# A change to a kernel

A Trainium2 kernel in Tile for eight cores. Each change is traced through the code before it is run; then its result is given, and at the end why.

## The inputs

From the reference program:

~~~python
D_MODEL = 2048
BATCH = 1
SEQ = 512
DEPTH = 1
CHUNK = 64
D_RNN = D_MODEL
LRU_HEADS = 8
LRU_BLOCK = D_RNN // LRU_HEADS
LRU_C = 8.0
CONV_W = 4
D_POOL = D_MODEL // 2
POOL_WINDOWS = (2, 4, 8, 16)
POOL_GROUPS = len(POOL_WINDOWS)
POOL_GW = D_POOL // POOL_GROUPS
N_BRANCH = 2
D_IN = 2 * D_RNN + D_POOL + N_BRANCH * D_MODEL
D_FF = 5632
FFN_CONV_W = 3
N_ADA = 6
EPS = 1e-6
kernel_name = "hybrid_rglru_pool_streaming_trunk"
_drawn_inputs = setup_float32
def setup_float32(seed: int = 0) -> dict:
    key = jax.random.key(0)
    ks = jax.random.split(key, 32)
    L, D = DEPTH, D_MODEL
    f32 = jnp.float32
    def nrm(k, shape, fan_in, mult=1.0):
        return jax.random.normal(k, shape, f32) * (mult * fan_in ** -0.5)
    def small(k, shape, s=0.02):
        return jax.random.normal(k, shape, f32) * s
    u = jax.random.uniform(ks[10], (L, D_RNN), f32, 0.9, 0.999)
    sig = u ** (1.0 / LRU_C)
    lam = jnp.log(sig) - jnp.log1p(-sig)
    return {
        "x": jax.random.normal(ks[0], (BATCH, SEQ, D), f32),
        "c": jax.random.normal(ks[1], (BATCH, D), f32),
        "ada_w": nrm(ks[2], (L, D, N_ADA * D), D, 0.5),
        "ada_b": small(ks[3], (L, N_ADA * D)),
        "norm_mix_g": 1.0 + small(ks[4], (L, D)),
        "w_in": nrm(ks[5], (L, D, D_IN), D),
        "b_in": small(ks[6], (L, D_IN)),
        "conv_w": nrm(ks[7], (L, CONV_W, D_RNN), CONV_W),
        "conv_b": small(ks[8], (L, D_RNN)),
        "lru_wa": nrm(ks[9], (L, LRU_HEADS, LRU_BLOCK, LRU_BLOCK), LRU_BLOCK),
        "lru_ba": small(ks[11], (L, D_RNN)),
        "lru_wx": nrm(ks[12], (L, LRU_HEADS, LRU_BLOCK, LRU_BLOCK), LRU_BLOCK),
        "lru_bx": small(ks[13], (L, D_RNN)),
        "lru_lambda": lam,
        "pool_w": nrm(ks[14], (L, POOL_GROUPS, POOL_GW, POOL_GW), POOL_GW),
        "pool_b": small(ks[15], (L, D_POOL)),
        "pool_scale": 1.0 + small(ks[16], (L, D_POOL), 0.1),
        "proj_a": nrm(ks[17], (L, D_RNN, D), D_RNN),
        "proj_b": nrm(ks[18], (L, D_POOL, D), D_POOL),
        "w_out": nrm(ks[19], (L, D, D), D),
        "norm_ffn_g": 1.0 + small(ks[20], (L, D)),
        "w_up": nrm(ks[21], (L, D, 2 * D_FF), D),
        "ffn_conv_w": nrm(ks[22], (L, FFN_CONV_W, 2 * D_FF), FFN_CONV_W),
        "ffn_conv_b": small(ks[23], (L, 2 * D_FF)),
        "w_down": nrm(ks[24], (L, D_FF, D), D_FF),
        "final_g": 1.0 + small(ks[25], (D,)),
    }
def setup_float32(seed=0):
    import zlib
    import numpy as np
    out = dict(_drawn_inputs(seed))
    spreads = {}
    factors = {'norm_mix_g': 8.0,
     'b_in': 4.934,
     'conv_b': 4.944,
     'lru_wa': 2.674,
     'lru_ba': 45.294,
     'lru_bx': 21.689,
     'pool_b': 22.136,
     'pool_scale': 3.803,
     'norm_ffn_g': 8.0,
     'ffn_conv_b': 8.0,
     'final_g': 2.718}
    for name, (base, spread) in spreads.items():
        noise = np.random.default_rng([zlib.crc32(name.encode()), seed]).standard_normal(out[name].shape)
        drawn = base * np.exp(spread * noise) if base else spread * noise
        out[name] = jnp.asarray(drawn.astype(out[name].dtype))
    for name, factor in factors.items():
        out[name] = (out[name] * factor).astype(out[name].dtype)
    return out
def setup_inputs():
    return {k: jnp.asarray(v).astype(jnp.bfloat16) for k, v in setup_float32(0).items()}
~~~

## The kernel

This version passes the check below.

~~~python
import numpy as np
import ml_dtypes
import concourse.bass as bass
import concourse.tile as tile
from concourse import mybir
AX = ("core_a", "core_b", "hbm")
ACT = mybir.ActivationFunctionType
ALU = mybir.AluOpType
BF = mybir.dt.bfloat16
F32 = mybir.dt.float32
GROUPS = [list(range(8))]
EPS = 1e-6
PE_ = mybir.EngineType.PE
POOL_ = mybir.EngineType.Pool
SP_ = mybir.EngineType.SP
ACT_ = mybir.EngineType.Activation
def input_shard_spec():
    return {
        "conv_w": (None, None, AX),
        "conv_b": (None, AX),
        "lru_wa": (None, AX, None, None),
        "lru_wx": (None, AX, None, None),
        "lru_ba": (None, AX),
        "lru_bx": (None, AX),
        "lru_lambda": (None, AX),
        "proj_a": (None, None, AX),
        "proj_b": (None, None, AX),
        "w_out": (None, None, AX),
        "norm_ffn_g": (None, AX),
        "pool_w": (None, ("core_a", "core_b"), None, "hbm"),
        "pool_b": (None, AX),
        "pool_scale": (None, AX),
        "w_down": (None, AX, None),
    }
def _tables():
    wins = [2, 4, 8, 16]
    pt = np.zeros((8, 128, 24), np.float32)
    for r in range(8):
        w = wins[r // 2]
        for l, lv in enumerate((1, 2, 4, 8)):
            pt[r, :, l] = 1.0 if w > lv else 0.0
        pt[r, :, 4] = 1.0 / w
        for t in range(16):
            pt[r, :, 8 + t] = w / min(t + 1, w)
    sel = np.zeros((128, 8, 128), np.float32)
    for R in range(8):
        for a in range(16):
            for cb in range(8):
                sel[R * 16 + a, cb, a * 8 + cb] = 1.0
    bo = np.zeros((128, 128), np.float32)
    for q in range(128):
        for s in range(128):
            bo[q, s] = 1.0 / 2048 if q // 8 == s // 8 else 0.0
    sel8 = np.zeros((8, 128), np.float32)
    for q in range(128):
        sel8[q % 8, q] = 1.0
    return pt, sel.reshape(128, 1024), bo, sel8
def kernel(tc, ins, outs):
    nc = tc.nc
    out = outs[0]
    pid = nc.partition_id()
    pt_np, sel_np, bo_np, sel8_np = _tables()
    bf = ml_dtypes.bfloat16
    d_pt = nc.inline_tensor(pt_np, name="pooltab")
    d_sel = nc.inline_tensor(sel_np.astype(bf), name="selbig")
    d_bo = nc.inline_tensor(bo_np, name="blockones")
    d_sel8 = nc.inline_tensor(sel8_np, name="sel8")
    d_id = nc.inline_tensor(np.eye(128, dtype=np.float32).astype(bf), name="ident")
    import contextlib
    es = contextlib.ExitStack()
    with es:
        cp = es.enter_context(tc.tile_pool(name="const", bufs=1))
        wp = es.enter_context(tc.tile_pool(name="wts", bufs=1))
        ap_ = es.enter_context(tc.tile_pool(name="acts", bufs=1))
        tp = es.enter_context(tc.tile_pool(name="tmp", bufs=2))
        wq = es.enter_context(tc.tile_pool(name="wq", bufs=9))
        pp = es.enter_context(tc.tile_pool(name="psum", bufs=8, space=bass.MemoryType.PSUM))
        def ps(dt=F32, w=512):
            return pp.tile([128, w], dt, tag="ps", name="ps")
        es.enter_context(tc.manual_schedule(engines={PE_, POOL_, SP_, ACT_}))
        xall = ap_.tile([128, 4, 2048], BF, name="xall", tag="R1")
        xn = [xall[:, t, :] for t in range(4)]
        c16 = cp.tile([16, 128], BF, name="c16")
        nc.sync.dma_start(out=c16[:], in_=ins["c"][0].rearrange("(r p) -> r p", p=128))
        nc.scalar.dma_start(out=xn[0], in_=ins["x"][0, 0:128, :])
        ident = cp.tile([128, 128], BF, name="ident")
        nc.sync.dma_start(out=ident[:], in_=d_id[:, :])
        nc.scalar.dma_start(out=xn[1], in_=ins["x"][0, 128:256, :])
        for t in (2, 3):
            nc.sync.dma_start(out=xn[t], in_=ins["x"][0, t * 128 : (t + 1) * 128, :])
        vg28 = cp.tile([28, 128], BF, name="vg28")
        nc.scalar.dma_start(out=vg28[0:16, :], in_=ins["norm_mix_g"][0].rearrange("(r p) -> r p", p=128))
        nc.scalar.dma_start(
            out=vg28[16:28, :],
            in_=ins["ada_b"][0].rearrange("(s c) -> s c", s=6)[:, bass.ds(pid * 256, 256)].rearrange("s (r p) -> s r p", p=128),
        )
        adav = ins["ada_w"][0].rearrange("(j p) (s c) -> p j s c", p=128, s=6)
        ada = {}
        def hold(dst, src):
            nc.vector.tensor_copy(dst, src)
        def ada_load(sg, split=1, gate=None, pool=None):
            t = (pool or wq).tile([128, 16, 256], BF, name=f"ada{sg}", tag="w8" if pool is None else "R0")
            q = 16 // split
            if gate is not None:
                hold(t[0:1, 0, 0:1], gate)
            for i in range(split):
                nc.sync.dma_start(
                    out=t[:, i * q : (i + 1) * q, :], in_=adav[:, i * q : (i + 1) * q, sg, bass.ds(pid * 256, 256)]
                )
            ada[sg] = t
        ada_load(1, 2)
        ada_load(0, 2)
        v2a = cp.tile([21, 128], BF, name="v2a")
        v2b = cp.tile([8, 128], BF, name="v2b")
        v3 = cp.tile([64, 128], BF, name="v3")
        nc.vector.memset(v3[:], 0.0)
        def rows(v2, eng, r0, n, src):
            eng.dma_start(out=v2[r0 : r0 + n, :], in_=src.rearrange("(r p) -> r p", p=128))
        b_in = ins["b_in"][0]
        nc.gpsimd.dma_start(out=v2a[0:8, :], in_=ins["conv_w"][0].rearrange("k (r p) -> (k r) p", p=128))
        rows(v2a, nc.gpsimd, 8, 2, ins["conv_b"][0])
        nc.gpsimd.dma_start(
            out=v2a[16:20, :],
            in_=b_in[0:4096].rearrange("(s c) -> s c", s=2)[:, bass.ds(pid * 256, 256)].rearrange("s (r p) -> s r p", p=128),
        )
        rows(v2a, nc.gpsimd, 20, 1, b_in[bass.ds(pid * 128 + 4096, 128)])
        rows(v2a, nc.gpsimd, 10, 2, ins["lru_ba"][0])
        rows(v2a, nc.gpsimd, 12, 2, ins["lru_bx"][0])
        rows(v2a, nc.gpsimd, 14, 2, ins["lru_lambda"][0])
        w_in = ins["w_in"][0].rearrange("(j p) c -> p j c", p=128)
        def wload(name, src, ncol, split=1, gate=None):
            t = wq.tile([128, 16, ncol], BF, name=name, tag="w8") if ncol == 256 else ap_.tile([128, 16, ncol], BF, name=name, tag="X")
            q = 16 // split
            for i in range(split):
                if gate is not None and i == split - 1:
                    hold(t[0:1, i * q, 0:1], gate)
                nc.sync.dma_start(out=t[:, i * q : (i + 1) * q, :], in_=src[:, i * q : (i + 1) * q, :])
            return t
        ones8 = cp.tile([8, 128], F32, name="ones8")
        nc.vector.memset(ones8[:], 1.0 / 2048)
        epst = cp.tile([128, 1], F32, name="epst")
        nc.vector.memset(epst[:], EPS)
        onesb = cp.tile([128, 1], BF, name="onesb")
        nc.vector.memset(onesb[:], 1.0)
        cact = cp.tile([16, 128], BF, name="cact")
        nc.scalar.activation(cact[:], c16[:], ACT.Silu)
        identf = cp.tile([128, 128], F32, name="identf")
        nc.vector.tensor_copy(identf[:], ident[:])
        pst = ps(BF)
        nc.tensor.transpose(pst[:, 0:16], cact[:], ident[0:16, 0:16])
        cT = cp.tile([128, 16], BF, name="cT")
        nc.vector.tensor_copy(cT[:], pst[:, 0:16])
        vg = cp.tile([128, 28], F32, name="vg")
        nc.tensor.transpose(pst[:, 16:44], vg28[:], ident[0:28, 0:28])
        nc.vector.tensor_copy(vg[:], pst[:, 16:44])
        hT = ap_.tile([128, 16, 512], BF, name="hT", tag="H")
        sst_ = []
        jnk = ap_.tile([128, 2, 2048], BF, name="jnk", tag="PT")
        def xnorm(t):
            junk = jnk[:, t % 2, :]
            ss = tp.tile([128, 1], F32, name="ssx", bufs=4)
            if t < 2:
                nc.vector.tensor_tensor_reduce(
                    out=junk, in0=xn[t], in1=xn[t], scale=1.0 / 2048, scalar=0.0, op0=ALU.mult, op1=ALU.add, accum_out=ss[:]
                )
            else:
                nc.scalar.activation(junk, xn[t], ACT.Square, scale=float(2048 ** -0.5), accum_out=ss[:])
            sst_.append(ss)
        def xnorm2(t):
            ss = sst_[t]
            rr = tp.tile([128, 1], F32, name="rrx")
            nc.scalar.activation(rr[:], ss[:], ACT.Sqrt, bias=epst[:])
            nc.vector.reciprocal(rr[:], rr[:])
            nc.vector.tensor_scalar(out=xn[t], in0=xn[t], scalar1=rr[:], scalar2=None, op0=ALU.mult)
        def xtrans(t):
            for q in range(4):
                p = ps(BF)
                for i in range(4):
                    j = q * 4 + i
                    nc.tensor.transpose(p[:, i * 128 : (i + 1) * 128], xn[t][:, j * 128 : (j + 1) * 128], ident[:])
                dst = hT[:, q * 4 : q * 4 + 4, t * 128 : (t + 1) * 128]
                src = p[:].rearrange("p (i f) -> p i f", i=4)
                if t >= 2 and q % 2:
                    nc.scalar.copy(dst, src)
                else:
                    nc.vector.tensor_copy(dst, src)
        xnorm(0)
        xnorm2(0)
        xnorm(1)
        xnorm2(1)
        xnorm(2)
        xnorm2(2)
        xnorm(3)
        xnorm2(3)
        xtrans(0)
        xtrans(1)
        def matvec(sg, dst):
            wt = ada[sg]
            p = [ps(), ps()]
            for j in range(16):
                for m in range(2):
                    nc.tensor.matmul(
                        p[m][:, 0:1], lhsT=wt[:, j, m * 128 : (m + 1) * 128], rhs=cT[:, j : j + 1],
                        start=(j == 0), stop=(j == 15),
                    )
            for m in range(2):
                nc.vector.tensor_add(dst[:, m : m + 1], p[m][:, 0:1], vg[:, 16 + 2 * sg + m : 17 + 2 * sg + m])
        modo = cp.tile([128, 6, 2], F32, name="modo")
        matvec(1, modo[:, 0, :])
        xtrans(2)
        matvec(0, modo[:, 1, :])
        xtrans(3)
        modall = ap_.tile([128, 8, 2, 2], F32, name="modall")
        with tc.collective(replica_groups=GROUPS, shared_outs=[modall[:]], sems=1) as cc:
            sm = cc.sems
            inc = cc.remote_dma_broadcast_einops(modall[:], modo[:, 0:2, :], remote_sem=sm[0], repeat="R p s m -> S p R s m")
            cc.wait_inc(sm[0], inc, acquire=[modall[:]])
        nc.gpsimd.dma_start(
            out=v2b[0:4, :],
            in_=b_in[5120:9216].rearrange("(s c) -> s c", s=2)[:, bass.ds(pid * 256, 256)].rearrange("s (r p) -> s r p", p=128),
        )
        rows(v2b, nc.gpsimd, 4, 2, ins["norm_ffn_g"][0])
        rows(v2b, nc.gpsimd, 6, 1, ins["pool_b"][0])
        rows(v2b, nc.gpsimd, 7, 1, ins["pool_scale"][0])
        pwo = wp.tile([128, 2, 128], BF, name="pwo")
        nc.gpsimd.dma_start(out=pwo[:], in_=ins["pool_w"][0, 0].rearrange("(j p) c -> p j c", p=128))
        xo = ap_.tile([128, 4, 256], BF, name="xo", tag="S0")
        nc.gpsimd.dma_start(
            out=xo[:], in_=ins["x"][0].rearrange("(t p) c -> p t c", p=128)[:, :, bass.ds(pid * 256, 256)]
        )
        fcw, fcb = ins["ffn_conv_w"][0], ins["ffn_conv_b"][0].rearrange("(k c) -> k c", k=1)
        for k0, src in ((0, fcw), (3, fcb)):
            nk = src.shape[0]
            for base, off in ((0, 0), (20, 5632)):
                nc.gpsimd.dma_start(
                    out=v3[base + k0 * 5 : base + (k0 + nk) * 5, :],
                    in_=src[:, bass.ds(pid * 704 + off, 640)].rearrange("k (r p) -> k r p", p=128),
                )
            nc.gpsimd.dma_start(
                out=v3[40 + k0 : 40 + k0 + nk, :].rearrange("k (h c) -> k h c", h=2),
                in_=src.rearrange("k (h c) -> k h c", h=2)[:, :, bass.ds(pid * 704 + 640, 64)],
            )
        selbig = cp.tile([128, 8, 128], BF, name="selbig")
        nc.gpsimd.dma_start(out=selbig[:], in_=d_sel[:, :].rearrange("p (c q) -> p c q", c=8))
        bo = cp.tile([128, 128], F32, name="bo")
        nc.gpsimd.dma_start(out=bo[:], in_=d_bo[:, :])
        sel8 = cp.tile([8, 128], F32, name="sel8")
        nc.gpsimd.dma_start(out=sel8[:], in_=d_sel8[:, :])
        fg8 = cp.tile([8, 256], BF, name="fg8")
        nc.gpsimd.dma_start(out=fg8[:], in_=ins["final_g"].rearrange("(r p) -> r p", p=256))
        w_xr = wload("w_xr", w_in[:, :, bass.ds(pid * 256, 256)], 256, split=2, gate=modo[0:1, 1, 0:1])
        wa = wp.tile([128, 2, 256], BF, name="wa")
        nc.sync.dma_start(out=wa[:], in_=ins["lru_wa"][0, 0].rearrange("(j p) c -> p j c", p=128))
        wx = wp.tile([128, 2, 256], BF, name="wx")
        nc.sync.dma_start(out=wx[:], in_=ins["lru_wx"][0, 0].rearrange("(j p) c -> p j c", p=128))
        pooltab = cp.tile([128, 24], F32, name="pooltab")
        nc.sync.dma_start(out=pooltab[:], in_=d_pt[bass.ds(pid, 1), :, :].rearrange("o p f -> (o p) f"))
        w_pl = wload("w_pl", w_in[:, :, bass.ds(pid * 128 + 4096, 128)], 128)
        w_g = wload("w_g", w_in[:, :, bass.ds(pid * 256 + 2048, 256)], 256)
        gs1 = cp.tile([128, 8, 2], F32, name="gs1")
        nc.vector.scalar_tensor_tensor(
            out=gs1[:], in0=modall[:, :, 0, :], scalar=1.0, in1=vg[:, 0:16].rearrange("p (r m) -> p r m", m=2),
            op0=ALU.add, op1=ALU.mult,
        )
        sh1 = modall[:, :, 1, :]
        for j in range(16):
            g1, b1 = gs1[:, j // 2, j % 2 : j % 2 + 1], sh1[:, j // 2, j % 2 : j % 2 + 1]
            if j in (9, 12, 15):
                nc.scalar.activation(hT[:, j, :], hT[:, j, :], ACT.Identity, bias=b1, scale=g1)
            else:
                nc.vector.tensor_scalar(out=hT[:, j, :], in0=hT[:, j, :], scalar1=g1, scalar2=b1, op0=ALU.mult, op1=ALU.add)
        def zt(wt, m):
            p = ps()
            for j in range(16):
                nc.tensor.matmul(
                    p[:], lhsT=wt[:, j, m * 128 : (m + 1) * 128], rhs=hT[:, j, :], start=(j == 0), stop=(j == 15)
                )
            return p
        pv = ps(BF)
        nc.tensor.transpose(pv[:, 0:21], v2a[:], ident[0:21, 0:21])
        va = cp.tile([128, 21], F32, name="va")
        nc.vector.tensor_copy(va[:], pv[:, 0:21])
        vb = cp.tile([128, 8], F32, name="vb")
        wuv = ins["w_up"][0].rearrange("(j p) c -> p j c", p=128)
        w_up = []
        def wup_load(i, gate=None):
            nj = 3 if i < 5 else 1
            t = wq.tile([128, 3, 1408], BF, name=f"w_up{i}", tag="w8")
            if gate is not None:
                hold(t[0:1, 0, 0:1], gate)
            for d0, s0, n in ((0, 0, 704), (768, 5632, 640), (704, 5632 + 640, 64)):
                nc.sync.dma_start(
                    out=t[:, 0:nj, d0 : d0 + n],
                    in_=wuv[:, i * 3 : i * 3 + nj, bass.ds(pid * 704 + s0, n)],
                )
            w_up.append(t)
        xrb = ap_.tile([128, 2, 512], BF, name="xrb", tag="S1")
        def xconv(m):
            p = zt(w_xr, m)
            xs = tp.tile([128, 515], F32, name="xs", tag="g2", bufs=10)
            nc.vector.memset(xs[:, 0:3], 0.0)
            nc.scalar.activation(xs[:, 3:515], p[:], ACT.Identity, bias=va[:, 16 + m : 17 + m])
            xr = tp.tile([128, 512], F32, name="xr", tag="g2", bufs=10)
            nc.vector.tensor_scalar(
                out=xr[:], in0=xs[:, 3:515], scalar1=va[:, 6 + m : 7 + m], scalar2=va[:, 8 + m : 9 + m],
                op0=ALU.mult, op1=ALU.add,
            )
            for k in (2, 1, 0):
                dst = xrb[:, m, :] if k == 0 else xr[:]
                nc.vector.scalar_tensor_tensor(
                    out=dst, in0=xs[:, k : k + 512], scalar=va[:, 2 * k + m : 1 + 2 * k + m], in1=xr[:],
                    op0=ALU.mult, op1=ALU.add,
                )
            return xs
        xs = xconv(0)
        w_ga = wload("w_ga", w_in[:, :, bass.ds(pid * 256 + 5120, 256)], 256, gate=xs[0:1, 3:4])
        xs = xconv(1)
        w_gb = wload("w_gb", w_in[:, :, bass.ds(pid * 256 + 7168, 256)], 256, gate=xs[0:1, 3:4])
        lam = va[:, 14:16]
        nl = cp.tile([128, 2], F32, name="nl")
        nl_a = cp.tile([128, 2], F32, name="nl_a")
        nc.scalar.activation(nl_a[:], lam, ACT.Abs)
        nc.scalar.activation(nl_a[:], nl_a[:], ACT.Exp, scale=-1.0)
        nc.vector.tensor_scalar_add(nl_a[:], nl_a[:], 1.0)
        nc.scalar.activation(nl_a[:], nl_a[:], ACT.Ln)
        nc.vector.tensor_scalar_min(nl[:], lam, 0.0)
        nc.vector.tensor_sub(nl[:], nl[:], nl_a[:])
        nl4 = cp.tile([128, 2], F32, name="nl4")
        nl8 = cp.tile([128, 2], F32, name="nl8")
        nln4 = cp.tile([128, 2], F32, name="nln4")
        nc.vector.tensor_scalar_mul(nl4[:], nl[:], 4.0)
        nc.vector.tensor_scalar_mul(nl8[:], nl[:], 8.0)
        nc.vector.tensor_scalar_mul(nln4[:], nl[:], -4.0)
        hb = cp.tile([128, 4], F32, name="hb")
        nc.vector.tensor_scalar_mul(hb[:], va[:, 10:14], 0.5)
        p = zt(w_pl, 0)
        xp = tp.tile([128, 528], F32, name="xp", tag="g2", bufs=10)
        xq = tp.tile([128, 528], F32, name="xq", tag="g2", bufs=10)
        x0 = tp.tile([128, 512], F32, name="x0", tag="g2", bufs=10)
        nc.vector.memset(xp[:, 0:16], 0.0)
        nc.vector.memset(xq[:, 0:16], 0.0)
        nc.scalar.activation(xp[:, 16:528], p[:], ACT.Identity, bias=va[:, 20:21])
        nc.scalar.activation(x0[:], p[:], ACT.Identity, bias=va[:, 20:21])
        ada_load(2, gate=x0[0:1, 0:1])
        a, b = xp, xq
        for l, lv in enumerate((1, 2, 4, 8)):
            nc.vector.scalar_tensor_tensor(
                out=b[:, 16:528], in0=a[:, 16 - lv : 528 - lv], scalar=pooltab[:, l : l + 1], in1=a[:, 16:528],
                op0=ALU.mult, op1=ALU.add,
            )
            a, b = b, a
        nc.vector.tensor_mul(a[:, 16:32], a[:, 16:32], pooltab[:, 8:24])
        pm = tp.tile([128, 512], BF, name="pm", tag="g2", bufs=10)
        nc.vector.scalar_tensor_tensor(
            out=pm[:], in0=a[:, 16:528], scalar=pooltab[:, 4:5], in1=x0[:], op0=ALU.mult, op1=ALU.subtract
        )
        ya_all = ap_.tile([128, 8, 2, 512], BF, name="ya_all", tag="R0")
        p_all = ap_.tile([128, 8, 512], BF, name="p_all", tag="PA")
        yb = ap_.tile([128, 8, 512], BF, name="yb", tag="X")
        with tc.collective(replica_groups=GROUPS, shared_outs=[ya_all[:], p_all[:], yb[:]], sems=3) as cc:
            sm = cc.sems
            inc = cc.remote_dma_broadcast_einops(p_all[:], pm[:], remote_sem=sm[1], repeat="R p t -> S p R t")
            cc.wait_inc(sm[1], inc, acquire=[p_all[:]])
            p2 = ap_.tile([128, 2, 512], BF, name="p2")
            lg = []
            for m in range(2):
                pr = ps()
                for k in range(2):
                    nc.tensor.matmul(pr[:], lhsT=wa[:, k, m * 128 : (m + 1) * 128], rhs=xrb[:, k, :], start=(k == 0), stop=(k == 1))
                pi = ps()
                for k in range(2):
                    nc.tensor.matmul(pi[:], lhsT=wx[:, k, m * 128 : (m + 1) * 128], rhs=xrb[:, k, :], start=(k == 0), stop=(k == 1))
                lg.append((pr, pi))
            hts = []
            lt = []
            for m in range(2):
                pr, pi = lg[m]
                rt = tp.tile([128, 512], F32, name="rt", tag="g2", bufs=10)
                it = tp.tile([128, 512], F32, name="it", tag="g2", bufs=10)
                nc.scalar.activation(rt[:], pr[:], ACT.Tanh, bias=hb[:, m : m + 1], scale=0.5)
                nc.scalar.activation(it[:], pi[:], ACT.Tanh, bias=hb[:, 2 + m : 3 + m], scale=0.5)
                if m == 0:
                    ada_load(4, gate=it[0:1, 0:1])
                    nc.sync.dma_start(out=p2[:], in_=p_all[:, bass.ds((pid // 2) * 2, 2), :])
                else:
                    w_pbt = wq.tile([128, 8, 256], BF, name="w_pb", tag="w8")
                    w_pb = w_pbt[:]
                    hold(w_pb[0:1, 0, 0:1], it[0:1, 0:1])
                    nc.sync.dma_start(out=w_pb, in_=ins["proj_b"][0].rearrange("(j p) c -> p j c", p=128))
                    w_pa = wload("w_pa", ins["proj_a"][0].rearrange("(j p) c -> p j c", p=128), 256)
                at = tp.tile([128, 512], F32, name="at", tag="g2", bufs=10)
                e2 = tp.tile([128, 512], F32, name="e2", tag="g2", bufs=10)
                nc.scalar.activation(at[:], rt[:], ACT.Exp, scale=nl4[:, m : m + 1], bias=nl4[:, m : m + 1])
                nc.scalar.activation(e2[:], rt[:], ACT.Exp, scale=nl8[:, m : m + 1], bias=nl8[:, m : m + 1])
                nc.scalar.activation(rt[:], rt[:], ACT.Tanh, scale=nln4[:, m : m + 1], bias=nln4[:, m : m + 1])
                nc.vector.scalar_tensor_tensor(out=e2[:], in0=e2[:], scalar=1.0, in1=rt[:], op0=ALU.add, op1=ALU.mult)
                nc.vector.scalar_tensor_tensor(out=it[:], in0=it[:], scalar=1.0, in1=xrb[:, m, :], op0=ALU.add, op1=ALU.mult)
                lt.append((at, e2, it))
            for at, e2, it in lt:
                nc.scalar.activation(e2[:], e2[:], ACT.Sqrt, scale=0.25)
                nc.vector.tensor_mul(it[:], it[:], e2[:])
                ht = tp.tile([128, 512], F32, name="ht", tag="g2", bufs=10)
                nc.vector.tensor_tensor_scan(out=ht[:], data0=at[:], data1=it[:], initial=0.0, op0=ALU.mult, op1=ALU.add)
                hts.append(ht)
            gl = ap_.tile([128, 2, 512], BF, name="gl", tag="S2")
            ya = ap_.tile([128, 2, 512], BF, name="ya", tag="S3")
            for m in range(2):
                p = zt(w_g, m)
                nc.scalar.activation(gl[:, m, :], p[:], ACT.Gelu_apprx_tanh, bias=va[:, 18 + m : 19 + m])
            for m in range(2):
                nc.vector.tensor_mul(ya[:, m, :], hts[m][:], gl[:, m, :])
            inc = cc.remote_dma_broadcast_einops(ya_all[:], ya[:], remote_sem=sm[0], repeat="R p m t -> S p R m t")
            cc.wait_inc(sm[0], inc, acquire=[ya_all[:]])
            pv = ps(BF)
            nc.tensor.transpose(pv[:, 0:8], v2b[:], ident[0:8, 0:8])
            nc.vector.tensor_copy(vb[:], pv[:, 0:8])
            hg = cp.tile([128, 4], F32, name="hg")
            nc.vector.tensor_scalar_mul(hg[:], vb[:, 0:4], 0.5)
            ga = ap_.tile([128, 2, 512], BF, name="ga")
            gb = ap_.tile([128, 2, 512], BF, name="gb")
            def gate(i, wt, gt):
                for m in range(2):
                    p = zt(wt, m)
                    nc.scalar.activation(gt[:, m, :], p[:], ACT.Tanh, bias=hg[:, 2 * i + m : 2 * i + m + 1], scale=0.5)
            xoT = ap_.tile([128, 2, 512], BF, name="xoT")
            for m in range(2):
                p = ps(BF)
                for t in range(4):
                    nc.tensor.transpose(p[:, t * 128 : (t + 1) * 128], xo[:, t, m * 128 : (m + 1) * 128], ident[:])
                nc.vector.tensor_copy(xoT[:, m, :], p[:])
            gate(0, w_ga, ga)
            w_o = wload("w_o", ins["w_out"][0].rearrange("(j p) c -> p j c", p=128), 256, gate=ga[0:1, 1, 0:1])
            ada_load(3)
            pbs = cp.tile([128, 1], F32, name="pbs")
            nc.vector.tensor_mul(pbs[:], vb[:, 6:7], vb[:, 7:8])
            p = ps()
            for k in range(2):
                nc.tensor.matmul(p[:], lhsT=pwo[:, k, :], rhs=p2[:, k, :], start=(k == 0), stop=(k == 1))
            ybo = tp.tile([128, 512], BF, name="ybo", tag="g2", bufs=10)
            nc.vector.tensor_scalar(out=ybo[:], in0=p[:], scalar1=vb[:, 7:8], scalar2=pbs[:], op0=ALU.mult, op1=ALU.add)
            inc = cc.remote_dma_broadcast_einops(yb[:], ybo[:], remote_sem=sm[2], repeat="R p t -> S p R t")
            cc.wait_inc(sm[2], inc, acquire=[yb[:]])
        mgA = ap_.tile([128, 2, 8, 2, 256], BF, name="mgA", tag="R1")
        mgh = [mgA[:, 0], mgA[:, 1]]
        x2A = ap_.tile([128, 8, 2, 288], BF, name="x2A", tag="PT")
        x2B = ap_.tile([128, 8, 2, 256], BF, name="x2B", tag="PA")
        x2h = [x2A[:, :, :, 0:256], x2B[:]]
        sst = ap_.tile([8, 2, 256], F32, name="sst", tag="S0")
        ssh = [sst[:, h, :] for h in range(2)]
        m_sh2 = ap_.tile([128, 8, 2], F32, name="m_sh2")
        m_gt2 = ap_.tile([128, 8, 2], F32, name="m_gt2")
        col3 = tc.collective(
            replica_groups=GROUPS,
            shared_outs=[mgA[:], x2h[0], x2B[:], ssh[0], ssh[1], m_sh2[:], m_gt2[:]],
            sems=8,
        )
        cc = col3.__enter__()
        sm = cc.sems
        gate(1, w_gb, gb)
        wup_load(0)
        matvec(2, modo[:, 2, :])
        matvec(4, modo[:, 3, :])
        mc = cp.tile([128, 2], F32, name="mc")
        nc.vector.tensor_scalar_mul(mc[:], modo[:, 2, :], 0.5)
        gs2 = cp.tile([128, 2], F32, name="gs2")
        nc.vector.scalar_tensor_tensor(
            out=gs2[:], in0=modo[:, 3, :], scalar=1.0, in1=vb[:, 4:6], op0=ALU.add, op1=ALU.mult
        )
        x2b = ap_.tile([128, 2, 512], BF, name="x2b", tag="S3")
        rbt = ap_.tile([128, 2, 256], F32, name="rbt", tag="S1")
        rbs = [rbt[:, h, :] for h in range(2)]
        def wd_load(i):
            t = wq.tile([128, 2, 2048], BF, name=f"w_d{i}", tag="w8")
            nc.sync.dma_start(
                out=t[:, 0, :] if i == 2 else t[:],
                in_=ins["w_down"][0, 512:640, :] if i == 2
                else ins["w_down"][0, i * 256 : (i + 1) * 256, :].rearrange("(j p) c -> p j c", p=128),
            )
            if i == 2:
                nc.sync.dma_start(out=t[0:64, 1, :], in_=ins["w_down"][0, 640:704, :])
            return t
        for h in range(2):
            mg = tp.tile([128, 2, 256], BF, name="mg", tag="g2", bufs=10)
            hs = slice(h * 256, (h + 1) * 256)
            for m in range(2):
                pb = ps()
                for j in range(8):
                    nc.tensor.matmul(pb[:, 0:256], lhsT=w_pb[:, j, m * 128 : (m + 1) * 128], rhs=yb[:, j, hs], start=(j == 0), stop=(j == 7))
                tb = tp.tile([128, 256], F32, name="tb", tag="g2", bufs=10)
                nc.vector.scalar_tensor_tensor(out=tb[:], in0=gb[:, m, hs], scalar=1.0, in1=pb[:, 0:256], op0=ALU.add, op1=ALU.mult)
                if m == 0 and h == 1:
                    wup_load(1, tb[0:1, 0:1])
                pa = ps()
                for j in range(16):
                    nc.tensor.matmul(
                        pa[:, 0:256], lhsT=w_pa[:, j, m * 128 : (m + 1) * 128], rhs=ya_all[:, j // 2, j % 2, hs],
                        start=(j == 0), stop=(j == 15),
                    )
                ta = tp.tile([128, 256], F32, name="ta", tag="g2", bufs=10)
                nc.vector.scalar_tensor_tensor(out=ta[:], in0=ga[:, m, hs], scalar=1.0, in1=pa[:, 0:256], op0=ALU.add, op1=ALU.mult)
                nc.vector.tensor_add(mg[:, m, :], ta[:], tb[:])
            inc = cc.remote_dma_broadcast_einops(mgh[h], mg[:], remote_sem=sm[h], repeat="R p m t -> S p R m t")
            cc.wait_inc(sm[h], inc, acquire=[mgh[h]])
            if h == 0:
                matvec(3, modo[:, 4, :])
                inc = cc.remote_dma_broadcast_einops(m_sh2[:], modo[:, 4, :], remote_sem=sm[6], repeat="R p f -> S p R f")
                cc.wait_inc(sm[6], inc, acquire=[m_sh2[:]])
                for c in range(2):
                    nc.vector.tensor_copy(x2A[:, :, :, 256 + c], m_sh2[:])
        def wout(h, mid=None):
            hs = slice(h * 256, (h + 1) * 256)
            x2g = tp.tile([128, 2, 256], BF, name="x2g", tag="g2", bufs=10)
            x2s = tp.tile([128, 2, 256], BF, name="x2s", tag="g2", bufs=10)
            for m in range(2):
                p = ps()
                for j in range(16):
                    nc.tensor.matmul(
                        p[:, 0:256], lhsT=w_o[:, j, m * 128 : (m + 1) * 128], rhs=mgh[h][:, j // 2, j % 2, :],
                        start=(j == 0), stop=(j == 15),
                    )
                nc.vector.scalar_tensor_tensor(
                    out=x2b[:, m, hs], in0=p[:, 0:256], scalar=mc[:, m : m + 1], in1=xoT[:, m, hs], op0=ALU.mult, op1=ALU.add
                )
                nc.vector.tensor_scalar(
                    out=x2g[:, m, :], in0=x2b[:, m, hs], scalar1=gs2[:, m : m + 1], scalar2=None, op0=ALU.mult
                )
                nc.scalar.activation(x2s[:, m, :], x2b[:, m, hs], ACT.Square)
                if m == 0 and mid is not None:
                    mid()
            inc = cc.remote_dma_broadcast_einops(x2h[h], x2g[:], remote_sem=sm[2 + h], repeat="R p m t -> S p R m t")
            cc.wait_inc(sm[2 + h], inc, acquire=[x2h[h]])
            return x2s
        def sumsq(h, x2s):
            p = ps()
            for m in range(2):
                nc.tensor.matmul(p[0:1, 0:256], lhsT=onesb[:], rhs=x2s[:, m, :], start=(m == 0), stop=(m == 1))
            ssr = tp.tile([1, 256], F32, name="ssr", tag="g2", bufs=10)
            nc.vector.tensor_copy(ssr[:], p[0:1, 0:256])
            if h == 0:
                wup_load(2, ssr[0:1, 0:1])
            else:
                wup_load(3, ssr[0:1, 0:1])
                wup_load(4)
                wup_load(5)
            inc2 = cc.remote_dma_broadcast_einops(ssh[h], ssr[:], remote_sem=sm[4 + h], repeat="R p f -> S (R p) f")
            cc.wait_inc(sm[4 + h], inc2, acquire=[ssh[h]])
        def rstd(h):
            p = ps()
            nc.tensor.matmul(p[:, 0:256], lhsT=ones8[:], rhs=ssh[h], start=True, stop=True)
            nc.scalar.activation(rbs[h], p[:, 0:256], ACT.Sqrt, bias=epst[:])
            nc.vector.reciprocal(rbs[h], rbs[h])
        xsA = wout(0)
        xsB = wout(1, lambda: sumsq(0, xsA))
        vf = cp.tile([128, 64], F32, name="vf")
        p = ps(BF)
        nc.tensor.transpose(p[:, 0:64], v3[:], ident[0:64, 0:64])
        nc.vector.tensor_copy(vf[:], p[:, 0:64])
        vw = cp.tile([128, 4, 11], F32, name="vw")
        nc.vector.tensor_copy(vw[:, :, 0:5], vf[:, 0:20].rearrange("p (k i) -> p k i", i=5))
        nc.vector.tensor_copy(vw[:, :, 5:10], vf[:, 20:40].rearrange("p (k i) -> p k i", i=5))
        nc.vector.tensor_copy(vw[:, :, 10], vf[:, 40:44])
        sumw = cp.tile([128, 11], F32, name="sumw")
        nc.vector.tensor_add(sumw[:], vw[:, 0, :], vw[:, 1, :])
        nc.vector.tensor_add(sumw[:], sumw[:], vw[:, 2, :])
        cbB = cp.tile([128, 11], F32, name="cbB")
        hal = cp.tile([128, 11, 2], F32, name="hal")
        u = ap_.tile([128, 6, 512], BF, name="u", tag="X")
        gt2b = cp.tile([128, 256], F32, name="gt2b")
        fgb = cp.tile([128, 256], F32, name="fgb")
        ov = out[0].rearrange("(t k) d -> t (k d)", t=4).rearrange("t (r q f) -> q t r f", r=8, q=128)
        def up_w(i, j):
            if i < 5:
                return w_up[j // 3][:, j % 3, i * 128 : (i + 1) * 128]
            if i < 10:
                return w_up[j // 3][:, j % 3, 768 + (i - 5) * 128 : 768 + (i - 4) * 128]
            return w_up[j // 3][:, j % 3, 640:768]
        def up_mm(p, i, h, j):
            n = 258 if h == 0 else 256
            xt = x2A if h == 0 else x2B
            nc.tensor.matmul(p[:, 0:n], lhsT=up_w(i, j), rhs=xt[:, j // 2, j % 2, 0:n], start=(j == 0), stop=(j == 15))
        def up_st(p, i, h):
            st = tp.tile([128, 258], F32, name="sup", tag="g2", bufs=10)
            if h == 0:
                nc.vector.tensor_scalar(out=st[:, 0:2], in0=p[:, 256:258], scalar1=-1.0, scalar2=None, op0=ALU.mult)
                nc.vector.scalar_tensor_tensor(
                    out=cbB[:, i : i + 1], in0=p[:, 256:257], scalar=sumw[:, i : i + 1], in1=vw[:, 3, i : i + 1],
                    op0=ALU.mult, op1=ALU.add,
                )
            else:
                nc.vector.tensor_copy(st[:, 0:2], hal[:, i, :])
            nc.vector.tensor_mul(st[:, 2:258], p[:, 0:256], rbs[h])
            if h == 0:
                nc.scalar.copy(hal[:, i, :], st[:, 256:258])
            return st
        def up_ev(p, i, h, st=None):
            if st is None:
                st = up_st(p, i, h)
            y = tp.tile([128, 256], F32, name="ycv", tag="g2", bufs=10)
            nc.scalar.activation(y[:], st[:, 2:258], ACT.Identity, bias=cbB[:, i : i + 1], scale=vw[:, 2, i : i + 1])
            for k in (1, 0):
                nc.vector.scalar_tensor_tensor(
                    out=y[:], in0=st[:, k : k + 256], scalar=vw[:, k, i : i + 1], in1=y[:], op0=ALU.mult, op1=ALU.add
                )
            return y
        def up(i, h):
            p = ps()
            for j in range(16):
                up_mm(p, i, h, j)
            return up_ev(p, i, h)
        def up_pair(i, h, pp2=None):
            hs = slice(h * 256, (h + 1) * 256)
            if pp2 is not None:
                y = up_ev(None, i, h, pp2[0])
            else:
                y = up(i, h) if i < 5 else up(10, h)
            sl = tp.tile([128, 256], F32, name="sl", tag="g2", bufs=10)
            if i < 5:
                nc.scalar.activation(sl[:], y[:], ACT.Silu)
                yl = up(5 + i, h) if pp2 is None else up_ev(None, 5 + i, h, pp2[1])
                nc.vector.tensor_mul(u[:, i, hs], sl[:], yl[:])
            else:
                nc.scalar.activation(sl[0:64, :], y[0:64, :], ACT.Silu)
                nc.vector.tensor_mul(u[0:64, 5, hs], sl[0:64, :], y[64:128, :])
        grp = [(ps(), ps()) for _ in range(3)]
        for j0 in range(0, 16, 3):
            if j0 == 3:
                sumsq(1, xsB)
            if j0 == 6:
                rstd(0)
            if j0 == 9:
                rstd(1)
            for i in range(3):
                for k in range(2):
                    for j in range(j0, min(j0 + 3, 16)):
                        up_mm(grp[i][k], i + 5 * k, 0, j)
        ada_load(5, pool=ap_, gate=rbs[1][0:1, 0:1])
        w_d = [wd_load(i) for i in range(3)]
        sts = [(up_st(grp[i][0], i, 0), up_st(grp[i][1], i + 5, 0)) for i in range(3)]
        for i in range(3):
            up_pair(i, 0, sts[i])
        up_pair(3, 0)
        x2n = ap_.tile([128, 4, 256], BF, name="x2n", tag="S2")
        for t2 in range(2):
            p = ps(BF)
            for t in (2 * t2, 2 * t2 + 1):
                for m in range(2):
                    c0 = (t % 2) * 256 + m * 128
                    nc.tensor.transpose(p[:, c0 : c0 + 128], x2b[:, m, t * 128 : (t + 1) * 128], ident[:])
            nc.scalar.copy(x2n[:, 2 * t2 : 2 * t2 + 2, :], p[:].rearrange("p (t c) -> p t c", t=2))
        up_pair(4, 0)
        up_pair(5, 0)
        matvec(5, modo[:, 5, :])
        inc = cc.remote_dma_broadcast_einops(m_gt2[:], modo[:, 5, :], remote_sem=sm[7], repeat="R p f -> S p R f")
        cc.wait_inc(sm[7], inc, acquire=[m_gt2[:]])
        col3.__exit__(None, None, None)
        x2r = ap_.tile([128, 4, 256], BF, name="x2r")
        rs_all = ap_.tile([128, 2, 256], BF, name="rs_all")
        ptl = ap_.tile([128, 2, 2048], BF, name="ptl", tag="PT")
        flg = ap_.tile([8, 4, 8], BF, name="flg")
        r0t = ap_.tile([128, 4, 2048], BF, name="r0t", tag="R0")
        parts, ptb = r0t[:, 0:2, :], r0t[:, 2:4, :]
        fin = ap_.tile([128, 4, 8, 256], BF, name="fin", tag="R1")
        with tc.collective(replica_groups=GROUPS, shared_outs=[x2r[:], rs_all[:], ptl[:], ptb, fin[:], flg[:]], shared_ins=[parts], sems=17) as cc:
            sm = cc.sems
            def down_mm(pn, t, n, i):
                kp = 128 if i < 5 else 64
                nc.tensor.matmul(
                    pn[:], lhsT=u[0:kp, i, t * 128 : (t + 1) * 128], rhs=w_d[i // 2][0:kp, i % 2, n * 512 : (n + 1) * 512],
                    start=(i == 0), stop=(i == 5),
                )
            def evac(part, n, pn):
                if n % 2:
                    nc.scalar.copy(part[:, n * 512 : (n + 1) * 512], pn[:])
                else:
                    nc.vector.tensor_copy(part[:, n * 512 : (n + 1) * 512], pn[:])
            def rs_send(part, t, sem):
                inc = cc.remote_dma_broadcast_einops(
                    flg[:, t, :], part[0:1, :].rearrange("p (n f) -> p n f", n=8)[:, :, 0], remote_sem=sm[(5, 13, 14)[t]], repeat="R p f -> S (R p) f"
                )
                cc.wait_inc(sm[(5, 13, 14)[t]], inc, acquire=[flg[:, t, :], part])
                inc = cc.remote_dma_broadcast_einops(
                    rs_all[:, t, :], part, remote_sem=sem, reduce="R (S a) (c f) -> S (a c) f", op=ALU.add, sizes={"c": 8},
                )
                cc.wait_inc(sem, inc, acquire=[rs_all[:, t, :]], acquire_for_writing=[part])
            def rs_send3(pt, c0, c1, sem):
                inc = cc.remote_dma_broadcast_einops(
                    pt[:, 1, c0:c1], pt[:, 0, c0:c1], remote_sem=sem, rearrange="R (S a) f -> S (R a) f"
                )
                cc.wait_inc(sem, inc, acquire=[pt[:, 1, c0:c1]])
            def rsum3(pt):
                p = ps()
                for cb in range(8):
                    nc.tensor.matmul(
                        p[:, 0:256], lhsT=selbig[:, cb, :], rhs=pt[:, 1, cb * 256 : (cb + 1) * 256],
                        start=(cb == 0), stop=(cb == 7),
                    )
                return p[:, 0:256]
            def down(t):
                pn = [ps() for _ in range(4)]
                for i in range(6):
                    for n in range(4):
                        down_mm(pn[n], t, n, i)
                part = parts[:, t, :] if t < 2 else ptb[:, 0, :]
                for n in range(4):
                    evac(part, n, pn[n])
                if t < 2:
                    rs_send(part, t, sm[1 + t])
                else:
                    rs_send3(ptb, 0, 2048, sm[3])
            def fnorm1(t, src=None):
                y = tp.tile([128, 256], F32, name="yfin", tag="g2", bufs=10)
                nc.vector.tensor_mul(y[:], rs_all[:, t, :] if src is None else src, gt2b[:])
                nc.vector.tensor_add(y[:], y[:], x2r[:, t, :])
                jk = tp.tile([128, 256], F32, name="jk", tag="g2", bufs=10)
                ss = tp.tile([128, 1], F32, name="ssf")
                nc.scalar.activation(jk[:], y[:], ACT.Square, accum_out=ss[:])
                return y, ss
            def fnorm2(t, y, ss, split=False):
                p2 = ps()
                nc.tensor.matmul(p2[:, 0:1], lhsT=bo[:], rhs=ss[:], start=True, stop=True)
                rr = tp.tile([128, 1], F32, name="rrf")
                nc.scalar.activation(rr[:], p2[:, 0:1], ACT.Sqrt, bias=epst[:])
                nc.vector.reciprocal(rr[:], rr[:])
                yo = tp.tile([128, 256], BF, name="yo", tag="g2", bufs=10)
                nc.vector.scalar_tensor_tensor(out=yo[:], in0=y[:], scalar=rr[:], in1=fgb[:], op0=ALU.mult, op1=ALU.mult)
                if split:
                    for z, (q0, sem) in enumerate(((0, sm[9 + t]), (64, sm[16]))):
                        inc = cc.remote_dma_broadcast_einops(
                            fin[q0 : q0 + 64, t, :, :], yo[q0 : q0 + 64, :], remote_sem=sem, repeat="R q f -> S q R f"
                        )
                        cc.wait_inc(sem, inc, acquire=[fin[q0 : q0 + 64, t, :, :]])
                    nc.sync.dma_start(out=ov[0:64, t], in_=fin[0:64, t])
                    nc.scalar.dma_start(out=ov[64:128, t], in_=fin[64:128, t])
                    return
                return yo
            def send(t, yo):
                inc = cc.remote_dma_broadcast_einops(fin[:, t, :, :], yo[:], remote_sem=sm[9 + t], repeat="R q f -> S q R f")
                cc.wait_inc(sm[9 + t], inc, acquire=[fin[:, t, :, :]])
                nc.sync.dma_start(out=ov[:, t], in_=fin[:, t])
            inc = cc.remote_dma_broadcast_einops(x2r[:], x2n[:], remote_sem=sm[0], rearrange="R (S a) t f -> S (a R) t f")
            cc.wait_inc(sm[0], inc, acquire=[x2r[:]])
            gtr = cp.tile([8, 256], F32, name="gtr")
            fg8f = tp.tile([8, 256], F32, name="fg8f", tag="g2", bufs=10)
            nc.vector.tensor_copy(fg8f[:], fg8[:])
            up_pair(0, 1)
            p = ps()
            for m in range(2):
                nc.tensor.transpose(p[0:8, m * 128 : (m + 1) * 128], m_gt2[:, :, m], identf[:])
            nc.vector.tensor_copy(gtr[:], p[0:8, 0:256])
            down(0)
            down(1)
            up_pair(1, 1)
            p = ps()
            nc.tensor.matmul(p[:, 0:256], lhsT=sel8[:], rhs=gtr[:], start=True, stop=True)
            nc.tensor.matmul(p[:, 256:512], lhsT=sel8[:], rhs=fg8f[:], start=True, stop=True)
            nc.vector.tensor_copy(gt2b[:], p[:, 0:256])
            nc.vector.tensor_copy(fgb[:], p[:, 256:512])
            up_pair(2, 1)
            f0 = fnorm1(0)
            up_pair(3, 1)
            send(0, fnorm2(0, *f0))
            f1 = fnorm1(1)
            up_pair(4, 1)
            send(1, fnorm2(1, *f1))
            up_pair(5, 1)
            dum = cp.tile([128, 1], F32, name="dum")
            nc.scalar.activation(dum[:], epst[:], ACT.Sqrt)
            down(2)
            part = ptl[:, 0, :]
            for n in range(4):
                if n < 3:
                    pn = ps()
                    for i in range(6):
                        down_mm(pn, 3, n, i)
                    (nc.scalar.copy if n == 1 else nc.vector.tensor_copy)(part[:, n * 512 : (n + 1) * 512], pn[:])
                    rs_send3(ptl, n * 512, (n + 1) * 512, sm[(4, 6, 7)[n]])
                else:
                    for q in range(2):
                        pn = ps()
                        c0 = 1536 + q * 256
                        for i in range(6):
                            kp = 128 if i < 5 else 64
                            nc.tensor.matmul(
                                pn[:, 0:256], lhsT=u[0:kp, i, 384:512], rhs=w_d[i // 2][0:kp, i % 2, c0 : c0 + 256],
                                start=(i == 0), stop=(i == 5),
                            )
                        (nc.vector.tensor_copy if q else nc.scalar.copy)(part[:, c0 : c0 + 256], pn[:, 0:256])
                        rs_send3(ptl, c0, c0 + 256, sm[(8, 15)[q]])
                if n == 1:
                    f2 = fnorm1(2, rsum3(ptb))
                if n == 2:
                    yo2 = fnorm2(2, *f2)
            send(2, yo2)
            f3 = fnorm1(3, rsum3(ptl))
            fnorm2(3, *f3, split=True)
~~~

## The check

Each version is built for the chip and then run in the instruction-level simulator with its race detector on. The run must end, and the outputs must be finite and agree with the reference within bounds. A version can fail by a data race, a semaphore race, a deadlock, NaN or inf, wrong values, a read of memory that it has not written, or a refusal by the build. The simulator fills memory that was never written with NaN and refuses most reads of bytes that still belong to an earlier tile. Tile gives a tile its slot at its first write; tiles of one tag take their slots in the order in which the code first writes them, while other ready work may be reordered; a deadlock over slots is found when the kernel is built.

## Change 1, to the kernel above

~~~diff
--- before.py
+++ after.py
@@ -598,7 +598,7 @@
             y = tp.tile([128, 256], F32, name="ycv", tag="g2", bufs=10)
             nc.scalar.activation(y[:], st[:, 2:258], ACT.Identity, bias=cbB[:, i : i + 1], scale=vw[:, 2, i : i + 1])
             for k in (1, 0):
-                nc.vector.scalar_tensor_tensor(
+                (nc.gpsimd if h == 0 and k == 0 and 5 <= i < 8 else nc.vector).scalar_tensor_tensor(
                     out=y[:], in0=st[:, k : k + 256], scalar=vw[:, k, i : i + 1], in1=y[:], op0=ALU.mult, op1=ALU.add
                 )
             return y
@@ -617,7 +617,7 @@
             if i < 5:
                 nc.scalar.activation(sl[:], y[:], ACT.Silu)
                 yl = up(5 + i, h) if pp2 is None else up_ev(None, 5 + i, h, pp2[1])
-                nc.vector.tensor_mul(u[:, i, hs], sl[:], yl[:])
+                (nc.gpsimd if h == 0 else nc.vector).tensor_mul(u[:, i, hs], sl[:], yl[:])
             else:
                 nc.scalar.activation(sl[0:64, :], y[0:64, :], ACT.Silu)
                 nc.vector.tensor_mul(u[0:64, 5, hs], sl[0:64, :], y[64:128, :])
@@ -758,14 +758,14 @@
             up_pair(2, 1)
             f0 = fnorm1(0)
             up_pair(3, 1)
-            send(0, fnorm2(0, *f0))
             f1 = fnorm1(1)
             up_pair(4, 1)
-            send(1, fnorm2(1, *f1))
+            send(0, fnorm2(0, *f0))
             up_pair(5, 1)
             dum = cp.tile([128, 1], F32, name="dum")
             nc.scalar.activation(dum[:], epst[:], ACT.Sqrt)
             down(2)
+            send(1, fnorm2(1, *f1))
             part = ptl[:, 0, :]
             for n in range(4):
                 if n < 3:
@@ -789,7 +789,6 @@
                 if n == 1:
                     f2 = fnorm1(2, rsum3(ptb))
                 if n == 2:
-                    yo2 = fnorm2(2, *f2)
-            send(2, yo2)
+                    send(2, fnorm2(2, *f2))
             f3 = fnorm1(3, rsum3(ptl))
             fnorm2(3, *f3, split=True)
~~~

### Trace

1. Hunks, in order.
   - `up_ev`: the k=0 tap for h=0, i in 5, 6, 7 goes to `nc.gpsimd`; it touches `st`, `vw`, `y` (tag g2).
   - `up_pair`: for h=0, i<5, the product into `u` (tag X) goes to `nc.gpsimd`.
   - `send(0, …)` moves behind `fnorm1(1)` and `up_pair(4, 1)`, and `send(1, …)` behind `down(2)`: g2, ssf, rrf, one ps slot each, sm[9], sm[10], `fin`.
   - `send(2, …)` moves into the loop at n=2: sm[11], `fin[:, 2]`. The name `yo2` goes, and its only reader goes with it.

2. Are the new Pool operands legal? The tap reads `st[:, 0:256]`, a `[128,1]` scalar `vw[:, 0, i:i+1]` and `y`, and writes `y`; all are SBUF F32 from `tp` or `cp`. The product reads `sl` and `yl` (F32) and writes `u[:, i, hs]` (bf16 SBUF). The PSUM source is consumed earlier, in `nc.vector.tensor_mul(st[:, 2:258], p[:, 0:256], rbs[h])`. So the Trainium skill's ban on GpSimd touching PSUM is not met. The skill lists `TENSOR_TENSOR` on GpSimd; for the three-operand form it does not say, so a build refusal keeps a small chance.

3. Does the Pool tap read finished bytes? For i=5: ACT writes `y`, DVE does k=1 in place, Pool does k=0 in place, then Pool multiplies `sl` by that `y`. ACT to DVE to Pool are ordinary tile dependencies with generated semaphores. The Pool pair runs on identical partitions 0..127 both times, so Q7 core k reads only what core k wrote; the stale-read warning about another core's partitions does not apply. `hal`, written by ACT from `st[:, 256:258]`, is only a second reader of `st`.

4. Who reads `u`? `down_mm` takes `u[0:kp, i, t*128:…]`. Columns 0..255 for i<5 now come from Pool, i=5 and all h=1 from DVE; the regions are disjoint, and PE waits on the writers through the same tile. The first write of `u` is now Pool's at i=0; tag X previously held `yb`, whose readers are the `pb` matmuls, earlier in PE order. That release depends on nothing after the Pool product.

5. Could Pool's fixed order make a cycle? Pool is in `manual_schedule`. The products stand after the broadcasts of `sumsq(1, xsB)`, and before the sm[7] broadcast of `matvec(5)`. The product i=0 needs h=0 up results, which need `x2A` (sm[2], m_sh2) and `rbs[0]` (sm[4]); all of those sends precede it on every core's Pool queue. Even if the waits sat on Pool, everything waited for is issued earlier. No backward edge.

6. g2 slots at h=0: `sts` holds 6; trip i=0 adds y, sl, y = 9 of 10 before the Pool product. By i=1 two `st` and three others are freed, so 4+3 = 7; i=2 has fewer. Pool frees later than DVE did, but its operation precedes the next tile in code, so this is only a delay.

7. g2 at h=1 after the move: call f0's y tile n, jk n+1, `up_pair(3,1)` n+2..n+6, f1's y n+7, jk n+8, `up_pair(4,1)` n+9..n+13, with `fnorm2(0)` reading n only afterwards. Does tile n+10 need n's slot? Under a strict ring of ten it would, and `sl` of `up_pair(5,1)`, n+17, would need n+7's: a build deadlock. Tile however takes slots from a free pool. Live at the worst point: two y tiles plus about st, y, sl, st, y = 7, under 10. It closes on that allocation rule.

8. ssf has bufs=2 through `tp`: f0's and f1's `ss` are now both live, exactly 2. The third, f2's, is first written at n=1, after `fnorm2(0)` and `fnorm2(1)` have read the others. It fits with none spare. rrf is used within each `fnorm2`. PSUM: `down(2)` uses 4 of 8, evacuated before anything depends on the p2 of `fnorm2(1)`.

9. Semaphores: sm[9+t] keeps one broadcast and one wait for t=0, 1, 2; sm[12] and sm[16] stay with the split. Each send targets its own `fin[:, t]`, so the new order against sm[3], sm[8] and sm[15] leaves no shared count. SP's `ov[:, t]` stores move with their sends, and the final split stores follow. `fnorm2(1)` reads `fgb`, written after `up_pair(1,1)`, still earlier.

10. The riskiest access is f0's `y` held across `up_pair(4, 1)`; the free-pool allocation with `bufs=10` and at most about 7 live closes it. Next are the two live `ss` tiles, which just fit, and the Pool form of `scalar_tensor_tensor`, undecided by what is printed. The forecast is a pass.

Verdict before the run: it passes the check (chance of passing: 79 in 100).

### Result

The version was refused by the build.

~~~text
ValueError: I-1301: Engine Pool is invalid for TensorScalarPtr instruction. Must be DVE. A scalar_tensor_tensor runs only on the Vector engine (DVE), and the compiler refuses the program. Use nc.vector.scalar_tensor_tensor
~~~

## Trying a fix

The build refuses a TensorScalarPtr instruction on engine Pool, I-1301: a `scalar_tensor_tensor` runs only on DVE. Only one line of the change puts that operation on Pool, the conditional callee in `up_ev`. It selects `nc.gpsimd` for h=0, k=0 and i in 5, 6, 7, so three calls are illegal; `up_ev(None, 5 + i, h, pp2[1])` makes them for `sts[0]` to `sts[2]`. Steps 2 and 10 of the trace left this form undecided. The repair tried here issues that tap on the Vector engine. Splitting it into a multiply and an add for Pool would again need a per-partition scalar there, likely the same instruction kind. The moved products are plain `tensor_mul`, and every other `scalar_tensor_tensor` is already on `nc.vector`, so only this line is at fault.

~~~diff
--- before.py
+++ after.py
@@ -599,5 +599,5 @@
             nc.scalar.activation(y[:], st[:, 2:258], ACT.Identity, bias=cbB[:, i : i + 1], scale=vw[:, 2, i : i + 1])
             for k in (1, 0):
-                (nc.gpsimd if h == 0 and k == 0 and 5 <= i < 8 else nc.vector).scalar_tensor_tensor(
+                nc.vector.scalar_tensor_tensor(
                     out=y[:], in0=st[:, k : k + 256], scalar=vw[:, k, i : i + 1], in1=y[:], op0=ALU.mult, op1=ALU.add
                 )
~~~

All taps are on DVE again, as in the passing kernel, so I-1301 has no source left. The Pool products into `u` and the three moved sends stay and have not been run yet. The products use SBUF operands and precede the sm[7] broadcast. Two `ssf` tiles fit bufs=2 exactly, and about 7 of 10 g2 slots are live at h=1. A slot deadlock or a race hidden by the refusal remains the smaller risk. Chance of passing: 88 in 100.

The patched version passed the check.

The run confirms that the Pool tap was the refused form and that the Pool `tensor_mul` products and the moved sends pass together once that tap is back on DVE; none was run alone, and the patched version was not run on a chip. Only the k=1 and k=0 taps are on DVE, not all taps: the k=2 tap is the `nc.scalar.activation` on ScalarE in every version. The patch cures the fault for the check. It gives up the tap's place on Pool, a part of the change. Another mend in `up_ev`, untried here: ScalarE multiplies by `vw`, and Pool only adds two tensors.

## Why change 1 failed

The rule comes from the message: a `scalar_tensor_tensor` becomes an instruction that Pool may not run, wherever its operands lie. The operands here were all F32 tiles in SBUF, so the ban on Pool operands in PSUM was not what failed. In the first kernel the plain `nc.vector.scalar_tensor_tensor` protected these lines.

On a chip. The build refuses this version, so no program exists and nothing reaches a chip.

The trace in hindsight. Step 2 went wrong. It established that the operands lie in SBUF and left a build refusal "a small chance". Legal memory was checked; the engine's right to the instruction was left open and then weighed too lightly.

The printed code gave a warning: every `scalar_tensor_tensor` in the first kernel is on `nc.vector`, and the diff introduces the first on Pool. The Trainium skill's page "GPSIMD Engine Reference" lists `memset` and `tensor_copy` as common operations and works through a `TENSOR_TENSOR` add, while its page "VectorE: DVE Perf Modes" names `scalar_tensor_tensor` in its section on Vector instructions. Together they made this the leading risk. Step 10 instead ranked a long-lived `y` first.

The slot counts of steps 6 to 8 hold. The patched version leaves the moved sends and the Pool products untouched, and the build and the run accepted them.

To carry over. When a change moves an instruction to another engine, check that this engine accepts that instruction form as well as its operands' memories: a `scalar_tensor_tensor` is refused on Pool, while a `tensor_mul` on SBUF tiles was accepted there.
